# A change to a kernel

A Trainium2 kernel in raw Bass. Each change is traced through the code before it is run; then its result is given, and at the end why.

## The inputs

From the reference program:

~~~python
D_MODEL = 1024
BATCH = 1
SEQ = 512
DEPTH = 2
N_MIXERS = 2
N_POOL_GROUPS = 4
POOL_GROUP = D_MODEL // N_POOL_GROUPS
POOL_WINDOWS = (2, 4, 8, 16)
N_HEADS = 16
QK_NOPE = 64
QK_ROPE = 32
V_HEAD = 64
Q_LORA = D_MODEL // 4
KV_LORA = D_MODEL // 8
ROPE_THETA = 10000.0
D_FF = 11 * D_MODEL // 4
Q_BLOCK = 128
EPS = 1e-6
N_MOD = 9
N_POOL_LAYERS = (DEPTH + 1) // 2
N_MLA_LAYERS = DEPTH // 2
ATTN_SCALE = (QK_NOPE + QK_ROPE) ** -0.5
HEAD_DIM = 64
SB_HEADS = 8
SB_WIDTH = SB_HEADS * HEAD_DIM
NSA_HEADS = 8
NSA_KV_HEADS = 2
NSA_GROUP = NSA_HEADS // NSA_KV_HEADS
NSA_WIDTH = NSA_HEADS * HEAD_DIM
NSA_KV_WIDTH = NSA_KV_HEADS * HEAD_DIM
NSA_BRANCHES = 3
CMP_LEN = 32
CMP_STRIDE = 16
CMP_HIDDEN = 256
SEL_BLOCK = 64
SEL_TOP_N = 8
WINDOW = 512
NORM_EPS = 1e-6
FORCED_BONUS = 1e4
NEG_INF = -1e30
N_IN = 4 * SB_WIDTH + NSA_WIDTH + 6 * NSA_KV_WIDTH + NSA_BRANCHES * NSA_HEADS + NSA_WIDTH + 2 * D_MODEL
_drawn_inputs = setup_inputs
def setup_inputs(seed=0):
    out = dict(first_inputs(seed))
    for name, value in second_inputs(seed + 1).items():
        if name != "x":
            out[name + "_2"] = value
    return out
def setup_inputs(seed=0):
    import zlib
    import numpy as np
    out = dict(_drawn_inputs(seed))
    spreads = {}
    factors = {'pool_b': 3.956,
     'mla_q_norm': 6.183,
     'norm_g_2': 8.0,
     'q_norm_g_2': 8.0,
     'k_norm_g_2': 8.0,
     'cmp_pe_2': 8.0,
     'cmp_b1_2': 8.0}
    for name, (base, spread) in spreads.items():
        noise = np.random.default_rng([zlib.crc32(name.encode()), seed]).standard_normal(out[name].shape)
        drawn = base * np.exp(spread * noise) if base else spread * noise
        out[name] = __import__('jax').numpy.asarray(drawn.astype(out[name].dtype))
    for name, factor in factors.items():
        out[name] = (out[name] * factor).astype(out[name].dtype)
    return out
~~~

## The kernel

This version passes the check below. Parts that the changes do not touch are left out, as marked.

~~~python
# ... lines 1 to 4 stand in the diff
ALU = mybir.AluOpType
ACT = mybir.ActivationFunctionType
AXX = mybir.AxisListType.X
F32 = mybir.dt.float32
F32R = mybir.dt.float32r
I32 = mybir.dt.int32
P = 128
D = 1024
S = 512
NC = D // P
FF = 2816
NF = FF // P
UNIT = NC * P
RAW, RING, LEAD = 2, 4, 2
PAIRS = (NF - 2) // 2
HALF = S // 2
HEADS = 16
EPS = 1e-6
ATTN_SCALE = 96 ** -0.5
# ... lines 24 to 30 left out
        self.sem, self.values, self.planned, self.given = sem, {}, 0, 0
# ... lines 32 to 39 left out
    def at(self, label):
        return self.values[label]
    def give(self, instruction, label):
        self.given += 1
        assert self.values[label] == self.given, (label, self.values[label], self.given)
        instruction.then_inc(self.sem, 1)
# ... lines 46 to 48 left out
class Buffer:
    def __init__(self, tile, sem):
        self.tile, self.sem, self.count, self.free = tile, sem, 0, None
    def plan(self):
        self.count += 16
        return self.count
class Chain:
    def __init__(self, engine, sem):
        self.engine, self.sem, self.n = engine, sem, 0
# ... lines 58 to 67 left out
        self.at, self.n = {}, 0
    def add(self, name, n):
        self.at[name] = self.n
# ... lines 71 to 81 left out
def kernel_program(nc, stream, ada, xT, params, consts, constsr, pool_band, mla_rope, rope_cst,
                   pos, w2, held, out, NU):
    col = param_columns()
    with ExitStack() as ctx:
        top = [(nc.sbuf_base + 63) // 64 * 64]
        def at(name, shape, dt=F32):
            size = 4 * int(np.prod(shape[1:]))
            made = nc.alloc_sbuf_tensor_at(name, shape, dt, offset=top[0])
            top[0] += (size + 31) // 32 * 32
            return made
# ... lines 92 to 128 left out
        U, T2, T3, T4 = range(4)
        top[0] = region
        t_hi = at("t_hi", [P, 4, 4, HALF], F32R)
        t_base = top[0]
        t_lo = at("t_lo", [P, 4, 4, HALF], F32R)
        t_sum = nc.alloc_sbuf_tensor_at("t_sum", [P, 4, 4, HALF], F32, offset=t_base)
# ... lines 135 to 137 left out
        h_full = nc.alloc_sbuf_tensor_at("h_full", [P, NC, S], F32, offset=a_base + 8 * 4 * S)
# ... lines 139 to 183 left out
        def sem(name):
            return ctx.enter_context(nc.semaphore(name))
# ... lines 186 to 220 left out
        full = Signal(sem("h_in_full"))
        combined = Signal(sem("combined"))
        combined_hi = Signal(sem("combined_hi"))
        combined_lo = Signal(sem("combined_lo"))
        summed = Signal(sem("weights_summed"))
# ... lines 226 to 231 stand in the diff
        def bank(g):
            return psum[:, g % 4]
        class Cursor:
            u, g, d, r, added = 0, 4, 0, 0, 0
        cur = Cursor()
        source, home, negated = {}, {}, set()
        def plan_loads(first, end):
            for u in range(first, end):
# ... lines 240 to 259 left out
        FFNS = ("ffn0", "ffn1", "ffn2", "ffn3")
        def plan_pre(L):
            if L in FULL:
# ... lines 263 to 270 left out
                for signal in (roots, inverses, spread):
                    signal.plan((L, "pre"))
# ... lines 273 to 276 left out
        def plan_post(L):
# ... lines 278 to 284 left out
            for which in ("r", "s"):
                for signal in (roots, inverses, spread):
                    signal.plan((F, which))
            for c in range(NC):
                x_ready.plan((L, c))
        def plan_ffn(L):
            u, g = own[L, "u"], own[L, "g"] = cur.u, cur.g
            plan_pre(L)
# ... lines 293 to 299 stand in the diff
                cur.g += 1
            for q in range(2):
                value.plan((L, "silu", q))
                evac.plan(("g", g + 2 * q))
                evac.values["g", g + 2 * q + 1] = evac.planned
# ... lines 305 to 315 left out
            for j in range(PAIRS):
# ... lines 317 to 370 left out
        def split_hi(act, u):
            if u >= own["units"]:
                return
            tile, ready, count = source[u]
            act.wait_ge(ready, count)
            if u >= RING:
                act.wait_ge(prod.sem, prod.at(("u", u - RING)))
            act.activation(w_hi[:, u % RING], tile, ACT.Copy,
                           scale=-1.0 if u in negated else 1.0).then_inc(hi_ready, 1)
        def split_lo(dve, u, early=False):
            if not early and (own["by_gpsimd"] <= u < own["ffn3", "u"] + LEAD or u >= own["by_gpsimd_2"] - LEAD):
                return
            if u == own["ffn3", "u"] + LEAD:
# ... lines 384 to 386 left out
            if u in negated:
                op = dve.scalar_tensor_tensor(out=w_lo[:, u % RING], in0=source[u][0], scalar=-1.0, in1=low,
                                              op0=ALU.mult, op1=ALU.subtract)
            else:
                op = dve.tensor_tensor(w_lo[:, u % RING], source[u][0], low, ALU.subtract)
            op.then_inc(lo_ready, 1)
        def low_gpsimd(pool, u):
            pool.wait_ge(hi_ready, u + 1)
            pool.tensor_tensor(w_lo[:, u % RING], source[u][0], w_hi[:, u % RING].bitcast(F32),
                               ALU.subtract).then_inc(lo_ready, 1)
        def lows_gpsimd(pool, first, end):
            pool.wait_ge(lo_ready, first)
            for u in range(first, end):
# ... lines 400 to 405 left out
        def three_passes(pe, dst, weights, moving, first=True, last=True, skip=False):
# ... lines 407 to 421 left out
        def dense_first(pe, L, u, g, units, lag=0):
# ... lines 423 to 452 left out
        class Preload:
            count = 0
        def preload(act, function):
            if Preload.count:
                act.wait_ge(preloaded, Preload.count)
            act.activation(warm[:], eps[:, 0:1], function).then_inc(preloaded, 1)
            Preload.count += 1
        WIDE = 64
        def column_sums(pe, squares, b, place, first=False):
# ... lines 462 to 468 left out
        def keep_busy(pe, b, count):
            for _ in range(count):
# ... lines 471 to 477 left out
        def first_squares_act(act):
            for c in range(NC):
                if c % 2 == 0:
                    act.wait_ge(x_loaded[c // 2], 16)
                sq_ready.give(act.activation(square_tiles[c], X[:, c], ACT.Square, scale=1.0 / 32), ("ffn0", "pre", c))
                if c == 3:
                    act.wait_ge(row_spread, 1)
                    act.activation(silu_row[:, 0:S], psum[:, 0], ACT.Copy)
                    act.activation(silu_row[:, S:D], psum[:, 1], ACT.Copy).then_inc(row_ready, 1)
# ... lines 487 to 489 left out
            dve.wait_ge(sq_ready.sem, sq_ready.at(("ffn0", "pre", 0)))
            for c in range(1, NC):
                dve.wait_ge(sq_ready.sem, sq_ready.at(("ffn0", "pre", c)))
# ... lines 493 to 503 left out
        def gathered_pe(pe, L):
            for part, c in enumerate((NC - 2, NC - 1)):
                pe.wait_ge(x_squares.sem, x_squares.at((L, "pre", c)))
                sums.give(column_sums(pe, sq[:, part], 4, 0, first=(part == 0)), (L, "pre", c))
        def gather_dve(dve, order, L, c):
# ... lines 509 to 513 left out
            elif c < NC - 1:
# ... lines 515 to 530 left out
        def pre_act(act, L, shift=None, between=None):
            for c in range(NC):
                act.wait_ge(scaled.sem, scaled.at((L, c)))
                if shift is None:
                    op = act.activation(h_hi[:, c], tb[:, c % 2], ACT.Copy)
                else:
                    op = act.activation(h_hi[:, c], tb[:, c % 2], ACT.Identity, bias=mod[:, shift, c:c + 1])
                part_hi.give(op, (L, c))
# ... lines 539 to 546 stand in the diff
                if L in FFNS:
                    dve.wait_ge(full.sem, full.at((L, c - 2)))
            scaled.give(dve.scalar_tensor_tensor(out=tb[:, c % 2], in0=X[:, c], scalar=columns[:, c:c + 1],
                                                 in1=psum[:, 5], op0=ALU.mult, op1=ALU.mult), (L, c))
        def low_dve(dve, L, c, shift):
            dve.wait_ge(part_hi.sem, part_hi.at((L, c)))
            if shift is None:
                op = dve.tensor_tensor(h_lo[:, c], tb[:, c % 2], h_hi[:, c].bitcast(F32), ALU.subtract)
            else:
                op = dve.scalar_tensor_tensor(out=h_lo[:, c], in0=tb[:, c % 2], scalar=mod[:, shift, c:c + 1],
                                              in1=h_hi[:, c].bitcast(F32), op0=ALU.add, op1=ALU.subtract)
            h_ready.give(op, (L, c))
        def column_dve(dve, own_order, to, gains, index, weight=1.0):
            dve.wait_ge(mod_biased, index - 1)
            own_order.step(dve.scalar_tensor_tensor(out=to[:], in0=mod[:, index], scalar=1.0, in1=gains,
# ... lines 562 to 564 left out
        def pre_dve(dve, L, columns, shift=None):
# ... lines 566 to 571 left out
        def post_chunk_act(act, L, n, g, y, scale=1.0 / 32, bias=0.0):
# ... lines 573 to 587 left out
            act.activation(to_y, bank(g + n), ACT.Square, scale=scale, bias=bias).then_inc(sq_ready.sem, 1)
            if units_ahead:
                split_hi(act, ahead(L) + 1)
            act.activation(to_z, y(n), ACT.Square, scale=1.0 / 32).then_inc(sq_ready.sem, 1)
# ... lines 592 to 714 left out
        def columns_act(act, c):
            g = col.at["norm_g"] + c
            act.wait_ge(mod_blocks, c + 1)
            act.activation(acol[:, c:c + 1], mod[:, 1, c:c + 1], ACT.Identity, scale=par[:, g:g + 1],
                           bias=par[:, g:g + 1]).then_inc(columns_made, 1)
            made = c + 1 + sum(e < c for e in SHIFT_BY_PE)
            if c in SHIFT_BY_PE:
                b = col.at["ada_b"] + c
                act.wait_ge(shift_sums, SHIFT_BY_PE.index(c) + 1)
# ... lines 724 to 726 left out
            else:
                act.wait_ge(shift_by_dve, c - sum(e < c for e in SHIFT_BY_PE) + 1)
            act.wait_ge(columns_made, made)
        def first_chunk_act(act, c):
            act.wait_ge(scaled.sem, scaled.at(("ffn0", c)))
            part_hi.give(act.activation(h_hi[:, c], h_full[:, c], ACT.Identity, scale=acol[:, c:c + 1],
                                        bias=mod[:, 0, c:c + 1]), ("ffn0", c))
            full.give(act.activation(h_full[:, c], h_full[:, c], ACT.Identity, scale=acol[:, c:c + 1],
                                     bias=mod[:, 0, c:c + 1]), ("ffn0", c))
        def dot_dve(dve, row, j, n):
            b = col.at["ada_b"] + NC * j + n
            return dve.tensor_tensor_reduce(out=row, in0=row, in1=silu_row[:], op0=ALU.mult, op1=ALU.add, scale=1.0,
# ... lines 739 to 745 left out
        def first_scale_dve(dve, c):
            scaled.give(dve.tensor_tensor(h_full[:, c], X[:, c], psum[:, 5], ALU.mult), ("ffn0", c))
        def first_low_dve(dve, c):
            dve.wait_ge(part_hi.sem, part_hi.at(("ffn0", c)))
            dve.wait_ge(full.sem, full.at(("ffn0", c)))
            h_ready.give(dve.tensor_tensor(h_lo[:, c], h_full[:, c], h_hi[:, c].bitcast(F32), ALU.subtract), ("ffn0", c))
        def first_chunks_dve(dve, u0):
            dve.wait_ge(spread.sem, spread.at(("ffn0", "pre")))
# ... lines 754 to 780 left out
        POST = {"ffn0": (gains(0, 0), 2, 0.5, "pool"), "pool": (gains(0, 1), 5, 1.0, "ffn1"),
                "ffn1": (gains(0, 2), 8, 0.5, "ffn2"), "ffn2": (gains(1, 0), 11, 0.5, "mla"),
                "mla": (gains(1, 1), 14, 1.0, "ffn3"), "ffn3": (gains(1, 2), 17, 0.5, ("hy", 0))}
        PRE = {"pool": (gains(0, 1), 3), "ffn1": (gains(0, 2), 6), "ffn2": (gains(1, 0), 9),
               "mla": (gains(1, 1), 12), "ffn3": (gains(1, 2), 15)}
# ... lines 786 to 788 left out
        def post_columns(dve, own_order, L):
            own_gains, gate, weight, after = POST[L]
            column_dve(dve, own_order, bcol, own_gains(1), gate, weight)
            if L not in FFNS:
# ... lines 793 to 797 left out
                column_dve(dve, own_order, acol, next_gains(0), shift + 1)
        def follow(dve, own_order, L, y):
            after = POST[L][3]
            if after in PRE:
                post_dve(dve, own_order, L, y, after, acol, PRE[after][1])
# ... lines 803 to 823 stand in the diff
            return [tile[:, 2 * k + odd, HALF * second:HALF * second + HALF] for k in range(4)]
        def moving_h(odd, second):
            return list(zip(halves_of(h_hi, odd, second), halves_of(h_lo, odd, second)))
        def moving_t(x):
            return [(t_hi[:, x, k], t_lo[:, x, k]) for k in range(4)]
# ... lines 829 to 832 left out
        def pair_pe(pe, L, j):
            u = own[L, j]
            of_a, of_b, of_c = pair_banks(j)
            def product(r, b, moving, first):
                pe.wait_ge(lo_ready, u + r + 1)
                for half in range(2):
                    mm = three_passes(pe, psum[:, b, HALF * half:HALF * half + HALF],
# ... lines 840 to 842 left out
            def bank_free(name):
                if j >= 2:
                    pe.wait_ge(joined.sem, joined.at((L, j - 2, name)))
                elif j == 1:
# ... lines 847 to 850 left out
            if j == 0:
                pe.wait_ge(combined_lo.sem, combined_lo.at((L, U)))
            product(1, of_c, moving_t(U), True)
            pe.wait_ge(snap.sem, snap.at((L, j, "p1")))
            if j == 0:
                pe.wait_ge(combined_lo.sem, combined_lo.at((L, T2)))
            product(2, of_b, moving_t(T2), False)
# ... lines 858 to 860 left out
            if j == 0:
                pe.wait_ge(combined_lo.sem, combined_lo.at((L, T3)))
            product(4, of_b, moving_t(T3), False)
            product(5, of_c, moving_h(1, 1), False)
            pe.wait_ge(snap.sem, snap.at((L, j, "u3")))
            if j == 0:
                pe.wait_ge(combined_lo.sem, combined_lo.at((L, T4)))
            product(6, of_b, moving_t(T4), False)
        def first_chunks_pe(pe, L, u0, g0):
# ... lines 870 to 878 left out
            for c in range(NC):
# ... lines 880 to 884 left out
                for m in range(2, 4):
                    for late_c in late.get(c, ()):
# ... lines 887 to 889 left out
        def ffn_pe(pe, L):
# ... lines 891 to 904 left out
            for j in range(PAIRS):
                pair_pe(pe, L, j)
            u1, g1 = own[L, "down"], own[L, "gd"]
            for k in range(24):
# ... lines 909 to 913 left out
                if m == 0:
                    free_bank(pe, g1 + n)
                    if n == 1:
                        pe.wait_ge(joined.sem, joined.at((L, PAIRS - 1, "m1")))
# ... lines 918 to 923 left out
        def keep_act(act, L, j, name, r, until):
# ... lines 925 to 928 left out
            snap.give(act.activation(kept(name), psum[:, b], ACT.Copy), (L, j, name))
# ... lines 930 to 933 left out
        def a_hi_act(act, L, i):
            act.wait_ge(prod.sem, prod.at(("u", own[L, PAIRS - 1] + A_HI_AFTER[i])))
# ... lines 936 to 939 left out
            a_hi_ready.give(act.activation(a_two_hi(i), a_two(i), ACT.Copy, scale=-1.0 if i else 1.0), (L, i))
        def a_lo_dve(dve, L, i):
            dve.wait_ge(a_hi_ready.sem, a_hi_ready.at((L, i)))
            a_ready.give(dve.scalar_tensor_tensor(out=a_two_lo(i), in0=a_two(i), scalar=-1.0 if i else 1.0,
                                                  in1=a_two_hi(i).bitcast(F32), op0=ALU.mult, op1=ALU.subtract),
                         (L, i))
        def pair_act(act, L, j):
            u, final = own[L, j], j == PAIRS - 1
# ... lines 948 to 967 left out
            if final:
                a_hi_act(act, L, 5)
            split_hi(act, u + 9)
            gate_act(act, L, j, 1)
            if final:
# ... lines 973 to 979 stand in the diff
            if L == "ffn0":
                preload(act, ACT.Silu)
# ... lines 982 to 989 stand in the diff
            combine_hi_act(act, L, U)
            for q in range(2):
                split_hi(act, u0 + 4 + q)
                combine_hi_act(act, L, (T2, T3)[q])
                act.wait_ge(prod.sem, prod.at(("g", g0 + 2 * q)))
                value.give(act.activation(ta[:, q], bank(g0 + 2 * q), ACT.Silu), (L, "silu", q))
            split_hi(act, u0 + 6)
            combine_hi_act(act, L, T4)
            for j in range(PAIRS):
# ... lines 999 to 1011 left out
        def sum_1_dve(dve, L, j):
            if j < PAIRS:
# ... lines 1014 to 1016 left out
        def sum_2_dve(dve, L, j):
            if j < PAIRS:
# ... lines 1019 to 1031 left out
        def products_dve(dve, L, j):
            q = 2 + 2 * j
            dve.wait_ge(value.sem, value.at((L, j, 2)))
            joined.give(dve.tensor_tensor(a[:, q:q + 2, HALF:S], two(ta[:, 1]), two(sq[:, 1]), ALU.mult), (L, j, "m2"))
            dve.wait_ge(prod.sem, prod.at(("u", own[L, j] + 6)))
            joined.give(dve.tensor_tensor(a[:, q:q + 2, 0:HALF], two(ta[:, 0]), two(psum[:, pair_banks(j)[1]]),
                                          ALU.mult), (L, j, "m1"))
        def pair_dve(dve, L, j):
            u, final = own[L, j], j == PAIRS - 1
# ... lines 1041 to 1051 left out
            if j == 0:
                combine_lo_dve(dve, L, T4)
# ... lines 1054 to 1071 left out
        def combine_u_dve(dve, L):
            even = h_full[:, 0:NC:2]
            dve.wait_ge(full.sem, full.at((L, NC - 2)))
            combined.give(dve.tensor_tensor(t_sum[:, U], even[:, :, 0:HALF], even[:, :, HALF:S], ALU.subtract), (L, U))
        def combine_dve(dve, L):
            even, odd = (h_full[:, side:NC:2] for side in range(2))
            first, second = slice(0, HALF), slice(HALF, S)
            if L != "ffn0":
                combine_u_dve(dve, L)
            dve.wait_ge(full.sem, full.at((L, NC - 1)))
            if L in ("ffn0", "ffn3"):
                sum_1_dve(dve, L, 0)
# ... lines 1084 to 1092 stand in the diff
        def plain_dve(dve, L, q):
            g = own[L, "g"] + 2 * q
            dve.wait_ge(value.sem, value.at((L, "silu", q)))
            dve.wait_ge(prod.sem, prod.at(("g", g + 1)))
            evac.give(dve.tensor_tensor(a[:, q], ta[:, q], bank(g + 1), ALU.mult), ("g", g))
        def ffn_dve(dve, own_order, L, gains, mods):
            u0, g0 = own[L, "u"], own[L, "g"]
# ... lines 1100 to 1102 left out
            split_lo(dve, u0 + 4)
            split_lo(dve, u0 + 5)
            sum_2_dve(dve, L, 0)
            combine_lo_dve(dve, L, T2)
            plain_dve(dve, L, 0)
# ... lines 1108 to 1115 stand in the diff
            products_dve(dve, L, PAIRS - 1)
            a_lo_dve(dve, L, 6)
            a_lo_dve(dve, L, 7)
            post_columns(dve, own_order, L)
            for k in range(24):
# ... lines 1121 to 1124 left out
                ada_down_dve(dve, L, k)
                if k == 23 and L == "ffn1":
                    sum_1_dve(dve, "ffn2", 0)
                if k == 21:
                    next_columns(dve, own_order, L)
# ... lines 1130 to 1135 stand in the diff
                pool.wait_ge(summed.sem, summed.at((L, j, 1)))
                pool.dma_start(xr[:, 0], stream[home[L, j, "a11"][2]], accum_op=ALU.add).then_inc(added, 16)
        def ada_piece(pool, t):
            if t == 2 * NC:
                pool.wait_ge(shift_by_dve, NC - len(SHIFT_BY_PE))
            else:
# ... lines 1142 to 1162 stand in the diff
                fetch(sp, u)
                fetch(sp, u + 1)
            if L == "ffn3":
                fetch(sp, u + 2)
                fetch(sp, u + 3)
# ... lines 1168 to 1170 left out
            if L not in ("ffn0", "ffn3"):
                fetch(sp, u + 2)
                fetch(sp, u + 3)
            for j in range(PAIRS):
# ... lines 1175 to 1181 left out
        def pool_pe(pe, L):
            u, g = own[L, "u"], own[L, "g"]
            for group in range(4):
# ... lines 1185 to 1190 left out
                for t in range(4):
                    tok = slice(t * P, (t + 1) * P)
# ... lines 1193 to 1201 left out
            for c in range(NC):
# ... lines 1203 to 1206 left out
                feat = slice(c * P, (c + 1) * P)
                for t in range(4):
# ... lines 1209 to 1216 left out
                    if t in (0, 3):
                        edge = slice(0, EDGE) if t == 0 else slice(S - EDGE, S)
# ... lines 1219 to 1223 left out
        def pool_act(act, L, before):
# ... lines 1225 to 1228 left out
            for n in range(8):
                if n == 4:
                    act.wait_ge(stage_loaded, 16)
                    part_hi.give(act.activation(band_hi[:], band[:], ACT.Copy), (L, "band"))
# ... lines 1233 to 1241 left out
        def pool_dve(dve, own_order, L):
            b, scale = col.at["pool_b"], col.at["pool_scale"]
            u, g = own[L, "u"], own[L, "g"]
            def low(n):
                pair, t = divmod(n, 4)
                cols = slice(512 * pair, 512 * pair + 512)
# ... lines 1248 to 1251 left out
            own_order.link(dve.tensor_tensor(pool_col[:, 0], bcol[:], par[:, scale:scale + NC], ALU.mult))
            own_order.step(dve.tensor_scalar(pool_col[:, 1], par[:, scale:scale + NC], 1.0 / 32, None, ALU.mult))
            scaled.give(dve.tensor_tensor(pool_col[:, 2], pool_col[:, 1], par[:, b:b + NC], ALU.mult), (L, "columns"))
            dve.wait_ge(part_hi.sem, part_hi.at((L, "band")))
            edges = (slice(EDGE, 2 * EDGE), slice(P, P + EDGE))
            own_order.link(dve.tensor_tensor(band_lo[:, 0], band[:, 0, :, edges[0]],
                                             band_hi[:, 0, :, edges[0]].bitcast(F32), ALU.subtract))
            h_ready.give(dve.tensor_tensor(band_lo[:, 1], band[:, 2, :, edges[1]],
                                           band_hi[:, 2, :, edges[1]].bitcast(F32), ALU.subtract), (L, "band"))
# ... lines 1261 to 1264 left out
            sum_1_dve(dve, "ffn1", 0)
# ... lines 1266 to 1269 left out
        def plan_softmax(L, A):
            for k in range(4 * A["tasks"]):
                for signal in (scores, peak, probs, probs_scaled, turned, turned_hi, turned_lo):
                    signal.plan((L, k))
        def softmax_pe(pe, L, A, extra):
# ... lines 1275 to 1282 left out
            def turn(k):
# ... lines 1284 to 1287 left out
                elif A["bank7"] != "mla" and k == 1:
# ... lines 1289 to 1299 left out
            for k in range(last):
# ... lines 1301 to 1304 left out
                if k >= 4 and k % 4:
                    values_pe(pe, L, A, k // 4 - 1, A["parts"].get(k % 4, ()))
# ... lines 1307 to 1311 left out
        def values_pe(pe, L, A, t, passes):
# ... lines 1313 to 1318 left out
            for n_pass in passes:
                wi, mi = A["passes"][n_pass]
                for j in range(n):
                    q, count = A["start"](t, j), n * n_pass + j
                    mm = pe.matmul(dst[:, q:S], A["values"](t, j)[wi],
                                   A["moving"](mi, t, P, j), start=(first and count == 0),
                                   stop=(final and count == len(A["passes"]) * n - 1), skip_group_check=True)
            if len(A["passes"]) - 1 in passes:
                prod.give(mm, ("pv", L, t))
        def softmax_act(act, L, A, extra):
            last = 4 * A["tasks"]
            def hi(k):
# ... lines 1331 to 1336 left out
                turned_hi.give(act.activation(
                    A["place"](0, t, rows, n, i),
                    psum[0:rows, 6 + k % 2, 0:n * P].rearrange("p (a n) -> p a n", n=P), ACT.Copy), (L, k))
# ... lines 1340 to 1356 left out
        def softmax_dve(dve, order, L, A, extra):
# ... lines 1358 to 1367 left out
            def scale(k):
# ... lines 1369 to 1377 left out
            def lo(k):
# ... lines 1379 to 1382 left out
                turned_lo.give(dve.tensor_tensor(
                    A["place"](1, t, rows, n, i), psum[0:rows, 6 + k % 2, 0:n * P].rearrange("p (a n) -> p a n", n=P),
                    A["place"](0, t, rows, n, i).bitcast(F32), ALU.subtract), (L, k))
# ... lines 1386 to 1388 left out
            for k in range(last):
                maximum(k + 1)
                scale(k)
# ... lines 1392 to 1404 left out
        def evac_split_act(act, g, hi, factor=1.0):
            act.wait_ge(prod.sem, prod.at(("g", g)))
            evac_hi.give(act.activation(hi, bank(g), ACT.Copy, scale=factor), g)
        def evac_split_dve(dve, g, hi, lo, factor=1.0):
            dve.wait_ge(evac_hi.sem, evac_hi.at(g))
            evac.give(dve.scalar_tensor_tensor(out=lo, in0=bank(g), scalar=factor, in1=hi.bitcast(F32),
                                               op0=ALU.mult, op1=ALU.subtract), ("g", g))
# ... lines 1412 to 1438 left out
        def plan_mla(L):
# ... lines 1440 to 1450 left out
            for n in ("nq", "nkv"):
                for signal in (sums, roots, inverses, spread):
                    signal.plan((L, n))
# ... lines 1454 to 1472 left out
            for c in range(4):
                for signal in (sums, scaled, part_hi, h_ready):
                    signal.plan((L, "rot", c))
# ... lines 1476 to 1494 left out
            for k in range(4 * HEADS):
# ... lines 1496 to 1500 left out
                kind = {(0, 0): "q", (0, 2): "k", (1, 0): "v"}.get((t % 2, i))
# ... lines 1502 to 1521 left out
        def mla_scores(pe, t, i, dst):
            q, ev = slice(i * P, (i + 1) * P), own["mla", "events"]
# ... lines 1524 to 1546 left out
        HALVES = (slice(0, 64), slice(64, P))
        ROPE_ROWS = {0: (64, 64), 1: (32, 32), 2: (96, 64), 3: (0, 32)}
        def mla_extra(L):
            def product(pe, kind, p):
# ... lines 1551 to 1556 left out
                elif kind == "k":
                    mm = three_passes(pe, bank(g), unit_blocks(u, [p]), [(kv_hi[:], kv_lo[:])])
                else:
                    for j in range(4):
                        tok = slice(j * P, (j + 1) * P)
# ... lines 1562 to 1564 left out
            def heads(kind, p):
                hi, lo = (qt_hi, qt_lo) if kind == "q" else (kt_hi, kt_lo)
                return [(slice(64 * side, 64 * side + 64), (2 * p + side) % 4, hi, lo) for side in range(2)]
            def values_view(g):
                return bank(g).rearrange("p (a b n) -> p a b n", a=4, b=2)
            def high(act, kind, p):
# ... lines 1571 to 1573 left out
                if kind == "v":
# ... lines 1575 to 1577 left out
                    evac_hi.give(act.activation(vt_hi[:, p % 2, :, 0:3:2, :], values_view(g), ACT.Copy), g)
                elif kind == "pv":
                    evac_split_act(act, g, on_hi[:, p])
                else:
                    act.wait_ge(prod.sem, prod.at(("g", g)))
                    for side, (rows, slot, hi, _) in enumerate(heads(kind, p)):
                        op = act.activation(hi[rows, slot], bank(g)[rows], ACT.Copy,
                                            scale=ATTN_SCALE if kind == "q" else 1.0)
                    evac_hi.give(op, g)
            def low(dve, kind, p):
# ... lines 1588 to 1592 left out
                if kind == "v":
                    op = dve.tensor_tensor(vt_lo[:, p % 2, :, 0:3:2, :], values_view(g),
                                           vt_hi[:, p % 2, :, 0:3:2, :].bitcast(F32), ALU.subtract)
                else:
                    for rows, slot, hi, lo in heads(kind, p):
                        op = dve.scalar_tensor_tensor(out=lo[rows, slot], in0=bank(g)[rows],
                                                      scalar=ATTN_SCALE if kind == "q" else 1.0,
                                                      in1=hi[rows, slot].bitcast(F32), op0=ALU.mult,
                                                      op1=ALU.subtract)
                evac.give(op, ("g", g))
            def run(eng, who, k, phase=0):
# ... lines 1604 to 1606 left out
                elif k == 4 * HEADS:
                    if who != "pe":
                        todo = [("pv", 7)]
                else:
# ... lines 1611 to 1614 left out
                    if who == "pe":
                        kind = {(0, 0): "q", (0, 2): "k", (1, 0): "v"}.get(at_)
                    else:
                        kind = {(0, 2): "q", (0, 3): "k", (1, 1): "v"}.get(at_)
# ... lines 1619 to 1626 left out
                for kind, p in todo:
                    if who == "pe":
                        product(eng, kind, p)
                    elif who == "act":
# ... lines 1631 to 1696 left out
        def split_value_act(act, label, src, hi, factor=1.0):
            act.wait_ge(scaled.sem, scaled.at(label))
            part_hi.give(act.activation(hi, src, ACT.Copy, scale=factor), label)
        def split_value_dve(dve, label, src, hi, lo):
            dve.wait_ge(part_hi.sem, part_hi.at(label))
            h_ready.give(dve.tensor_tensor(lo, src, hi.bitcast(F32), ALU.subtract), label)
        def mla_act(act, order, L):
            u, g = own[L, "u"], own[L, "g"]
            def zeros(c):
                tile = (qt_hi, qt_lo, kt_hi, kt_lo)[c // 2]
                rows, first = ((slice(96, 128), 0), (slice(0, 32), 1))[c % 2]
                act.activation(tile[rows, first:4:2], ones[rows, 0:1].unsqueeze(2).broadcast_to((32, 2, S)), ACT.Copy, scale=0.0)
            pre_act(act, L, 12, between=zeros)
            for tile in (vt_hi, vt_lo):
                op = act.activation(tile[:, :, :, 1, :].rearrange("p a b n -> p (a b) n"),
                                    ones[:, 0:1].unsqueeze(2).broadcast_to((P, 8, 64)), ACT.Copy, scale=0.0)
# ... lines 1713 to 1715 left out
            for c in range(3):
                act.wait_ge(evac.sem, evac.at(("g", g + c)))
                sq_ready.give(act.activation((sq[:, 0], sq[:, 1], ta[:, 0])[c], lat[:, c], ACT.Square,
                                             scale=1.0 / 16 if c < 2 else P ** -0.5), (L, "n", c))
# ... lines 1720 to 1727 left out
            for rows, first in ((slice(64, 96), 0), (slice(32, 64), 1)):
                op = act.activation(kt_hi[rows, first:4:2], tb[rows, 1:2].broadcast_to((32, 2, S)), ACT.Copy)
# ... lines 1730 to 1752 left out
        def mla_dve(dve, order, L):
# ... lines 1754 to 1776 left out
            for rows, first in ((slice(64, 96), 0), (slice(32, 64), 1)):
                op = dve.tensor_tensor(kt_lo[rows, first:4:2], tb[rows, 1:2].broadcast_to((32, 2, S)),
                                       kt_hi[rows, first:4:2].bitcast(F32), ALU.subtract)
# ... lines 1780 to 1923 left out
        MERGE_FIRST = [0]
        for kind, _, _ in MERGE:
            MERGE_FIRST.append(MERGE_FIRST[-1] + MERGE_LENGTH[kind])
        MERGE_UNITS, MERGE_STEP = 20, MERGE_FIRST[-1] // 96
# ... lines 1928 to 1942 left out
        def plan_hybrid(l):
# ... lines 1944 to 1973 left out
            for k in range(16):
                for signal in (zs, logs, softplus, exponent, weights, weights_lo):
                    signal.plan((L, k))
# ... lines 1977 to 2025 left out
            for signal in (std_ready, rstd_ready):
                signal.plan((L, "n"), (L, "n", 6))
# ... lines 2028 to 2090 left out
        def natural_pe(pe, u, g, per_unit, width, units_of, between=None):
            for m in range(units_of):
# ... lines 2093 to 2097 left out
                for t in range(4):
                    tok = slice(t * P, (t + 1) * P)
# ... lines 2100 to 2109 left out
        def sb_blocks(L, m):
            h, e = divmod(m, 2)
            if e == 0:
                return [(3, slice(3 * P, S), 4 + h % 2, 0), (2, slice(2 * P, S), 4 + h % 2, P)]
            g = own[L, "sbg", 0] + h // 2 + (2 if h % 2 else 0)
            return [(1, slice(P, S), 6 + h % 2, 0), (0, slice(0, S), g % 4, 0)]
        def sb_spans(L, m):
            blocks_of = sb_blocks(L, m)
            if m % 2 == 0:
                return [(psum[:, blocks_of[0][2], 0:3 * P], slice(0, 3 * P))]
            return [(psum[:, b, 0:S - j * P], slice(SB_AT[j], SB_AT[j] + S - j * P)) for j, _, b, _ in blocks_of]
        def sb_all(m):
            return slice(0, 3 * P) if m % 2 == 0 else slice(3 * P, SB_ALL)
# ... lines 2123 to 2126 left out
        def sb_pe(pe, L):
            def z(m):
# ... lines 2129 to 2138 left out
                for j, q, b, at_ in sb_blocks(L, m):
                    keys = slice(j * P, (j + 1) * P)
# ... lines 2141 to 2147 left out
            def accumulate(m):
                pe.wait_ge(softplus.sem, softplus.at((L, m)))
                for j, q, b, at_ in sb_blocks(L, m):
                    for jj in range(j, 4):
                        dst = psum[:, b, at_ + (jj - j) * P:at_ + S - j * P]
                        for part in (sp_hi, sp_lo):
                            mm = pe.matmul(dst, crr[:, R_NEGTRI if jj == j else R_NEGONES],
                                           part[:, m // 2 % 2, SB_AT[jj]:SB_AT[jj] + S - jj * P],
                                           start=False, stop=True, skip_group_check=True)
                exponent.give(mm, (L, m))
            def values(h):
# ... lines 2159 to 2165 left out
                for wi, mi in ((0, 0), (1, 0), (0, 1)):
                    for j in range(4):
                        v = (va_hi, va_lo)[wi][:, j, h // 2, h % 2:h % 2 + 2, :].rearrange("p a n -> p (a n)")
                        span = slice(SB_AT[j], SB_AT[j] + S - j * P)
# ... lines 2170 to 2182 left out
        def sb_act(act, order, L):
            def exps(m):
                if m < 16:
# ... lines 2186 to 2191 left out
                    order.link(act.activation(sb_t[:, sb_all(m)], sb_t[:, sb_all(m)], ACT.Exp, scale=-1.0))
# ... lines 2193 to 2220 left out
        def sb_out_act(act, L, p):
            act.wait_ge(evac.sem, evac.at(("g", own[L, "sbg", p])))
            part_hi.give(act.activation(ya_hi[:, p], rstd[:], ACT.Copy), (L, "ya", p))
        def sb_dve(dve, order, L):
            def softpluses(m):
# ... lines 2226 to 2234 left out
                softplus.give(dve.tensor_tensor(lo, t, hi.bitcast(F32), ALU.subtract), (L, m))
            def split_weights(m):
# ... lines 2237 to 2242 left out
                if m % 4 == 3:
                    spans = [slice(spans[0].start, WT_LAST), slice(WT_LAST, SB_ALL)]
                for n, span in enumerate(spans):
                    op = dve.tensor_tensor(weights_low(h, span), sb_w[:, span], wt_hi[h % 2][:, span].bitcast(F32),
                                           ALU.subtract)
# ... lines 2248 to 2342 left out
        def merge_act(act, L, k):
            for f in merge_ends(k - 1):
# ... lines 2345 to 2348 left out
                if kind == "ga":
                    if i >= 2:
                        act.wait_ge(filled.sem, filled.at((L, MERGE.index(("a", i - 2, unit - i % 2 - 1)))))
# ... lines 2352 to 2370 left out
        def merge_dve(dve, L, k):
            for f in merge_ends(k - 1):
                kind, i, unit = MERGE[f]
                if kind == "a":
                    dve.wait_ge(prod.sem, prod.at(("f", L, f)))
                    dve.wait_ge(gated.sem, gated.at((L, MERGE.index(("ga", i, unit - 2 + i % 2)))))
                    filled.give(dve.scalar_tensor_tensor(out=merged_a(i), in0=sq[:, i % 2], scalar=1.0,
                                                         in1=merge_bank(f), op0=ALU.add, op1=ALU.mult), (L, f))
            for f in range(len(MERGE)):
                if f == 0 or MERGE[f - 1][2] != MERGE[f][2]:
                    part = k - 1 - MERGE_FIRST[f] // MERGE_STEP
# ... lines 2382 to 3041 left out
        def _(sp):
# ... lines 3043 to 3070 left out
        def _(pool):
# ... lines 3072 to 3086 left out
        def _(pe):
# ... lines 3088 to 3097 left out
        def _(act):
# ... lines 3099 to 3116 left out
        def _(dve):
# ... lines 3118 to 3145 left out
def hybrid_units(units, blocks, w_in, cmp_w1, w_up_a, w_up_b, w_out):
# ... lines 3147 to 3158 left out
    def by_rows(m, per):
# ... lines 3160 to 3162 left out
        for k in range(0, NC, per):
            part = b[k:k + per].transpose(1, 0, 2).reshape(P, -1)
# ... lines 3165 to 3178 left out
def constants():
# ... lines 3180 to 3199 left out
    for g, w in enumerate((2, 4, 8, 16)):
        first, end = np.maximum(pos - w // 2, 0), np.minimum(pos + w // 2, S)
# ... lines 3202 to 3217 left out
def kernel(x, c, ada_w, ada_b, norm_g, ffn_w_in, ffn_w_out, pool_w, pool_b, pool_scale, mla_w_in,
# ... lines 3219 to 3235 left out
    def ffn_units(layer, sub):
        w_in, w_out = a_(ffn_w_in)[layer, sub], a_(ffn_w_out)[layer, sub]
        gate, up = blocks(w_in[:, :FF]), blocks(w_in[:, FF:])
        first = units(np.stack([gate, up], 1)[:2])
# ... lines 3240 to 3242 left out
        second = np.concatenate([units(down[n]) for n in range(NC)])
# ... lines 3244 to 3282 left out
~~~

## The check

Each version is built for the chip and then run in the instruction-level simulator with its race detector on. The run must end, and the outputs must be finite and agree with the reference within bounds. A version can fail by a data race, a semaphore race, a deadlock, NaN or inf, wrong values, a read of memory that it has not written, or a refusal by the build. The simulator fills memory that was never written with NaN and refuses most reads of bytes that still belong to an earlier tile.

## Change 1, to the kernel above

~~~diff
--- before.py
+++ after.py
@@ -1,4 +1,5 @@
 from contextlib import ExitStack
+from itertools import islice
 import numpy as np
 import concourse.bass as bass
 from concourse import mybir
@@ -226,6 +227,7 @@
         added = sem("weights_added")
         snap = Signal(sem("products_kept"))
         joined = Signal(sem("products_joined"))
+        parts_negated, odd_added, t2_added = sem("parts_negated"), sem("odd_added"), sem("t2_added")
         a_hi_ready = Signal(sem("a_hi_ready"))
         a_ready = Signal(sem("a_ready"))
         own = {}
@@ -293,7 +295,7 @@
             for c in range(NC):
                 full.plan((L, c))
             for x in (U, T2, T3, T4):
-                for signal in (combined, combined_hi, combined_lo):
+                for signal in (combined,) * (x in (U, T2)) + (combined_hi, combined_lo):
                     signal.plan((L, x))
             for m in range(4):
                 plan_unit(cur.g)
@@ -539,8 +541,16 @@
                 if L in FFNS:
                     full.give(act.activation(h_full[:, c], tb[:, c % 2], ACT.Identity, bias=mod[:, shift, c:c + 1]),
                               (L, c))
+                    if c:
+                        negate_act(act, L, c - 1)
                 if between is not None:
                     between(c)
+            if L in FFNS:
+                negate_act(act, L, NC - 1)
+        def negate_act(act, L, c):
+            x, part = ((T3, slice(HALF, S)), (T4, slice(0, HALF)))[c % 2]
+            act.wait_ge(full.sem, full.at((L, c)))
+            act.activation(t_sum[:, x, c // 2], h_full[:, c, part], ACT.Copy, scale=-1.0).then_inc(parts_negated, 1)
         def scale_dve(dve, L, c, columns):
             if c >= 2:
                 dve.wait_ge(h_ready.sem, h_ready.at((L, c - 2)))
@@ -803,21 +813,20 @@
             else:
                 g = col.at["norm_g_2"]
                 post_dve(dve, own_order, L, y, after, par[:, g:g + 8], None)
-        ADA = {"ffn0": range(2, 8), "ffn1": range(8, 13), "ffn2": range(13, 18), "ffn3": ()}
+        ROWS = {"ffn0": (16, 64), "ffn1": (64, 100), "ffn2": (100, 136), "ffn3": (136, 144)}
         SHIFT_BY_PE = (0, 1, 3, 5)
-        FIRST_ROWS = {"ffn0": 2, "ffn1": 0, "ffn2": 0}
+        FIRST_ROWS = {"ffn0": 2, "ffn1": 0, "ffn2": 0, "ffn3": 0}
+        PAIR_ROWS = {"ffn0": range(9), "ffn1": range(1, 9), "ffn2": range(1, 9), "ffn3": range(1, 5)}
         DOWN_ROWS = {"ffn0": (0, 1, 1, 1, 1, 1, 1, 2, 1, 1, 2, 2, 1, 2, 1, 2, 2, 1, 2, 1, 2, 0, 0, 0),
-                     "ffn1": (0, 1, 1, 1, 1, 1, 1, 1, 1, 1, 2, 1, 1, 1, 1, 1, 1, 2, 1, 1, 1, 0, 0, 0)}
-        DOWN_ROWS["ffn2"] = DOWN_ROWS["ffn1"]
+                     "ffn1": (0,) + 20 * (1,) + 3 * (0,), "ffn2": (0,) + 20 * (1,) + 3 * (0,), "ffn3": 24 * (0,)}
         def ada_blocks_dve(dve, L, first, count):
-            for t in range(NC * ADA[L][0] + first, NC * ADA[L][0] + first + count):
+            for t in range(ROWS[L][0] + first, ROWS[L][0] + first + count):
                 ada_block_dve(dve, t)
         def ada_pair_dve(dve, L, j, m):
-            if ADA[L] and j < PAIRS - 1:
-                ada_blocks_dve(dve, L, FIRST_ROWS[L] + 2 * j + m, 1)
+            if j in PAIR_ROWS[L]:
+                ada_blocks_dve(dve, L, FIRST_ROWS[L] + 2 * PAIR_ROWS[L].index(j) + m, 1)
         def ada_down_dve(dve, L, k):
-            if ADA[L]:
-                ada_blocks_dve(dve, L, FIRST_ROWS[L] + 2 * (PAIRS - 1) + sum(DOWN_ROWS[L][:k]), DOWN_ROWS[L][k])
+            ada_blocks_dve(dve, L, FIRST_ROWS[L] + 2 * len(PAIR_ROWS[L]) + sum(DOWN_ROWS[L][:k]), DOWN_ROWS[L][k])
         def pair_banks(j):
             return (0, 2, 1) if j % 2 else (7, 4, 5)
         def halves_of(tile, odd, second):
@@ -973,7 +982,12 @@
                 a_hi_act(act, L, 6)
                 a_hi_act(act, L, 7)
         def combine_hi_act(act, L, x):
-            act.wait_ge(combined.sem, combined.at((L, x)))
+            if x == T3:
+                act.wait_ge(odd_added, 16 * (FFNS.index(L) + 1))
+            elif x == T4:
+                act.wait_ge(t2_added, 16 * (FFNS.index(L) + 1))
+            else:
+                act.wait_ge(combined.sem, combined.at((L, x)))
             combined_hi.give(act.activation(t_hi[:, x], t_sum[:, x], ACT.Copy), (L, x))
         def ffn_act(act, L, shift):
             u0, g0 = own[L, "u"], own[L, "g"]
@@ -982,8 +996,12 @@
                 for c in range(NC):
                     columns_act(act, c)
                     first_chunk_act(act, c)
+                    if c >= 4:
+                        for e in {4: range(4)}.get(c, (c - 1,)):
+                            negate_act(act, L, e)
                     if c < 2:
                         split_hi(act, u0 + 2 + c)
+                negate_act(act, L, NC - 1)
             else:
                 pre_act(act, L, shift)
                 preload(act, ACT.Silu)
@@ -1084,9 +1102,6 @@
             dve.wait_ge(combined.sem, combined.at((L, U)))
             combined.give(dve.tensor_tensor(t_sum[:, T2], t_sum[:, U], odd[:, :, second], ALU.add), (L, T2))
             combine_lo_dve(dve, L, U)
-            combined.give(dve.tensor_tensor(t_sum[:, T3], odd[:, :, second], even[:, :, second], ALU.subtract), (L, T3))
-            dve.wait_ge(combined.sem, combined.at((L, T2)))
-            combined.give(dve.tensor_tensor(t_sum[:, T4], t_sum[:, T2], odd[:, :, first], ALU.subtract), (L, T4))
         def combine_lo_dve(dve, L, x):
             dve.wait_ge(combined_hi.sem, combined_hi.at((L, x)))
             combined_lo.give(dve.tensor_tensor(t_lo[:, x], t_sum[:, x], t_hi[:, x].bitcast(F32), ALU.subtract), (L, x))
@@ -1108,8 +1123,7 @@
             split_lo(dve, u0 + 6)
             combine_lo_dve(dve, L, T3)
             plain_dve(dve, L, 1)
-            if ADA[L]:
-                ada_blocks_dve(dve, L, 0, FIRST_ROWS[L])
+            ada_blocks_dve(dve, L, 0, FIRST_ROWS[L])
             for j in range(PAIRS):
                 pair_dve(dve, L, j)
             u1, g1 = own[L, "down"], own[L, "gd"]
@@ -1130,6 +1144,13 @@
                 if k % 3 == 2:
                     post_chunk_dve(dve, own_order, L, k // 3, g1, y_ffn)
             follow(dve, own_order, L, y_ffn)
+        def add_odd(pool, L):
+            pool.wait_ge(parts_negated, NC * (FFNS.index(L) + 1))
+            pool.wait_ge(full.sem, full.at((L, NC - 1)))
+            pool.dma_start(t_sum[:, T3], h_full[:, 1:NC:2, HALF:S], accum_op=ALU.add).then_inc(odd_added, 16)
+        def add_t2(pool, L):
+            pool.wait_ge(combined.sem, combined.at((L, T2)))
+            pool.dma_start(t_sum[:, T4], t_sum[:, T2], accum_op=ALU.add).then_inc(t2_added, 16)
         def add_weights(pool, L, j):
             if j < PAIRS:
                 pool.wait_ge(*own[L, j, "a21"])
@@ -1142,21 +1163,24 @@
                 pool.wait_ge(mod_blocks, t - 1 - NC)
             pool.dma_start(ada_raw[:, t % 2], ada[t]).then_inc(ada_loaded[t % 2], 16)
         def ffn_pool(pool, L):
-            add_weights(pool, L, 0)
-            t = ADA[L][0] * NC + (0 if L == "ffn0" else 2) if ADA[L] else 18 * NC
-            if ADA[L]:
-                for _ in range(FIRST_ROWS[L] + (2 if L == "ffn0" else 0)):
-                    ada_piece(pool, t)
-                    t += 1
+            if L in ("ffn0", "ffn3"):
+                add_odd(pool, L)
+                add_weights(pool, L, 0)
+            else:
+                add_weights(pool, L, 0)
+                add_odd(pool, L)
+            add_t2(pool, L)
+            end = ROWS[L][1] if L in ("ffn2", "ffn3") else ROWS[L][1] + 2
+            pieces = iter(range(ROWS[L][0] + (0 if L in ("ffn0", "ffn3") else 2), end))
+            for t in islice(pieces, FIRST_ROWS[L] + (2 if L in ("ffn0", "ffn3") else 0)):
+                ada_piece(pool, t)
             for j in range(PAIRS):
-                if ADA[L] and j < PAIRS - 1:
-                    ada_piece(pool, t)
-                    ada_piece(pool, t + 1)
-                    t += 2
+                if j in PAIR_ROWS[L]:
+                    for t in islice(pieces, 2):
+                        ada_piece(pool, t)
                 add_weights(pool, L, j + 1)
-            if ADA[L]:
-                for t in range(t, min((ADA[L][-1] + 1) * NC + 2, 18 * NC)):
-                    ada_piece(pool, t)
+            for t in pieces:
+                ada_piece(pool, t)
         def ffn_sp(sp, L):
             u = own[L, "u"]
             if L != "ffn0":
~~~

### Trace

1. The diff in order.
- `islice` is imported. Three raw semaphores are made: `parts_negated`, `odd_added`, `t2_added`.
- `plan_ffn` plans `combined` only for U and T2. `combined_hi` and `combined_lo` keep all four.
- `pre_act` and `ffn_act` gain `negate_act`, ScalarE writes into `t_sum[:, T3]` and `t_sum[:, T4]`.
- `ADA` becomes `ROWS` with `PAIR_ROWS`, and `DOWN_ROWS` changes.
- `combine_hi_act` waits on the DMA semaphores for T3 and T4.
- `combine_dve` loses the VectorE computation of T3 and T4.
- `add_odd` and `add_t2` are accumulating DMAs on the gpsimd queue. `ffn_pool` is reordered.

2. Are the values the same? Old T3 = odd second half minus even second half. `negate_act` for even c writes `-h_full[:, c, HALF:S]` to T3 slot c // 2, and `add_odd` adds `h_full[:, 1:NC:2, HALF:S]`. For odd c it writes `-h_full[:, c, 0:HALF]` to T4, and `add_t2` adds `t_sum[:, T2]`. Both formulas match. Shapes are [P, 4, 256] on both sides of each DMA. Source and destination are F32, and accumulation is issued from gpsimd, where the Trainium skill's DMA page requires it.

3. Does `parts_negated` reach its count? In ffn0, c=4 negates 0 to 3, c=5 gives 4, c=6 gives 5, c=7 gives 6, and the tail gives 7: eight. In `pre_act`, c=1 negates 0, c=7 negates 6, and the tail negates 7: eight. The waits are 8, 16, 24 and 32, as `NC * (FFNS.index(L) + 1)` gives. `odd_added` and `t2_added` rise by 16 once per FFN, with waits 16, 32, 48 and 64. The counts close.

4. Do the row counts agree? ffn0 needs 64 - 16 = 48. First rows give 2, nine pairs give 18, and the down rows sum to 28, so 48. ffn1 and ffn2 take 16 + 20 = 36 each. ffn3 takes four pairs, 8 rows, 136 to 143. Pool pieces for ffn1 are 66 to 101, for ffn2 102 to 135, and for ffn3 136 to 143, with two taken first and six in pairs. Each piece is issued once.

5. Are modulation columns early enough? ffn0 ends at row 63, which completes index 7; the pool layer and ffn1's pre-step need up to 7. ffn1 starts with index 8 and ends at row 99, so index 11 is complete for ffn2. ffn2 ends at 135, completing index 16 for mla and ffn3. Index 17 is rows 136 to 143, made in ffn3's pairs before `post_columns`. No column comes late on the printed lines.

6. Is the DMA read of `h_full` by `add_odd` protected? `h_full` starts at chunk 8 of `a`, by `offset=a_base + 8 * 4 * S`. `products_dve` writes `a[:, q:q + 2]` with q = 2 + 2j, reaching chunk 8 at j = 3. Before that, ScalarE waits `odd_added` in `combine_hi_act(act, L, T3)`, and VectorE waits `combined_hi` for T3 in `combine_lo_dve(dve, L, T3)`, ahead of the pair loop. That orders the read before the overwrite.

7. Now the T2 read. The allocation says `t_base = top[0]`, then `t_lo = at("t_lo", ...)`, then `t_sum` with `offset=t_base`. `at` places a tile at `top[0]`, so `t_lo` and `t_sum` begin at the same byte. Both are [P, 4, 4, HALF] with 4-byte elements, so each slot is 4 * 256 * 4 = 4096 bytes per partition. Slot T2 = 1 is bytes 4096 to 8191 from `t_base` in both. Writing `t_lo[:, T2]` therefore destroys `t_sum[:, T2]`.

8. Who reads and writes those bytes in ffn0?
- VectorE writes `t_sum[:, T2]` and gives `combined` (L, T2).
- ScalarE reads it for `t_hi[:, T2]` and gives `combined_hi` (L, T2).
- The gpsimd queue waits `combined.at((L, T2))` and issues `pool.dma_start(t_sum[:, T4], t_sum[:, T2], accum_op=ALU.add)`, whose completion raises `t2_added`.
- VectorE runs `combine_lo_dve(dve, L, T2)`, which waits only `combined_hi.at((L, x))` and writes `t_lo[:, T2]`.
In the old code the T4 subtraction had read `t_sum[:, T2]` and stood earlier on the VectorE queue than this write. The hunk removes that reader and puts a DMA in its place.

9. Could another wait place the VectorE write after the DMA? The only printed wait on `t2_added` is in `combine_hi_act` for x == T4. ScalarE reaches it after U, T2, T3, both `Silu` activations and `split_hi(act, u0 + 6)`. The first event VectorE takes from beyond it comes inside `pair_dve` at j = 0, where `combine_lo_dve(dve, L, T4)` also uses `combined_hi` for T4, well after the T2 low part. `split_lo(dve, u0 + 5)` uses a high part that ScalarE makes between its T2 and T3 copies, before the `t2_added` wait.

10. Could `sum_2_dve(dve, L, 0)` close it through `added`? Its wait is left out. A wait on `added` for pair 0 would be met by `add_weights(pool, L, 0)`, issued before `add_t2` in both branches of `ffn_pool`. Pair 1's additions are issued after `add_t2`, and they wait for `summed` of pair 1, which VectorE gives only after the T2 low part. Lines 1100 to 1102 are unchanged, so they cannot name the new semaphore `t2_added`.

11. Is the overlap also real in time? `combined` T2 releases both ScalarE and the gpsimd queue. The latter may still be waiting for eight negations and issuing `add_odd` and the pair-0 weight additions, while ScalarE needs one activation copy to release VectorE. The read may begin after the overwrite, in which case T4 would take the residual rather than the sum. The same pair of accesses recurs in ffn1, ffn2 and ffn3.

12. Remaining places. `add_t2` cannot overtake `add_odd`'s wait on all negations, so its destination has been written first. T3 and T4 low writes come after the DMA completions through ScalarE. The U low write touches only slot 0, and neither DMA reads U. The gpsimd queue does not wait on anything held behind `odd_added` on the printed lines, so no cycle appears. Earlier occupants of the T3 and T4 bytes are in lines left out; no claim rests on them.

13. Weighing: the counts, formulas and rows hold. The unordered pair is `add_t2`'s DMA read of `t_sum[:, T2]` against VectorE's write of `t_lo[:, T2]` over the same 4096 bytes per partition. It is present on every schedule and is first met in ffn0. Wrong values could follow, but the race detector should report first. The forecast is a data race.

Verdict before the run: it fails with a data race (chance of passing: 4 in 100).

### Result

The version failed with a data race.

~~~text
RaceCondition: Single-core race (core 0)
WRITE(t_lo_77) without proper synchronization with prior op READ(t_sum_78) that updates t2_added to 16, but this WRITE only waited on t2_added >= 0. The prior op is SDMA packets on SWDGE queue 0 (qPoolDynamic) engines 0,1,2,3,4,5,6,7,8,9,10,11,12,13,14,15 (#2 on engine 0).
Prior Instruction I-1221 :  PL DMACopy wait:S[combined]>=2 out=[dt.float32@t_sum_78_set+3072:[[4096, 128], [1, 1024]]] in=[dt.float32@t_sum_78_set+1024:[[4096, 128], [1, 1024]]] queue=qPoolDynamic mode=Copy oob_is_err=True cce_op=AluOpType.add single_packet=False ant_dge_precooked=False  update:S[t2_added]+=16
Current Instruction I-25893 : DVE TensorTensor wait:S[combined_hi]>=2 out=[dt.float32r@t_lo_77_set+1024:[[4096, 128], [1, 1024]]] in=[dt.float32@t_sum_78_set+1024:[[4096, 128], [1, 1024]], dt.float32@t_hi_76_set+1024:[[4096, 128], [1, 1024]]] op=AluOpType.subtract  update:S[combined_lo]++1
~~~

## Trying a fix

Steps 7 and 8 found this. I-1221 is `add_t2` reading `t_sum[:, T2]` at element 1024, and I-25893 is the `t_lo[:, T2]` write, waiting only `combined_hi` >= 2. VectorE needs `t2_added` at 16 per FFN before that write.

~~~diff
--- before.py
+++ after.py
@@ -1104,4 +1104,6 @@
             combine_lo_dve(dve, L, U)
         def combine_lo_dve(dve, L, x):
+            if x == T2:
+                dve.wait_ge(t2_added, 16 * (FFNS.index(L) + 1))
             dve.wait_ge(combined_hi.sem, combined_hi.at((L, x)))
             combined_lo.give(dve.tensor_tensor(t_lo[:, x], t_sum[:, x], t_hi[:, x].bitcast(F32), ALU.subtract), (L, x))
~~~

The full count of 16, 32, 48 or 64 puts each DMA read before the overwrite. No cycle shows: the negations, `combined` for T2 and `sum_2_dve(dve, L, 0)` all precede the new wait, and the next increment of `t2_added` follows it. The remaining risk is a hidden race where the earlier ScalarE negations meet former occupants of T3 and T4 bytes in later layers, on left-out lines. A pass is more likely than not. Chance of passing: 77 in 100.

The patched version read memory that it had not written, or went out of bounds.

~~~text
RuntimeError: Attempt to read data for sbuf tensor silu_row_87 (id: 44) accessed memory that's potentially conflicting with
  - on_lo_116 (line 90, 
~~~

### A second try, on top of the first

The t_lo_77 race no longer shows; another fault that it hid now does. The message, cut inside the line after on_lo_116, says that a read of silu_row_87 touches bytes conflicting with `on_lo`, a tile that mla's `evac_split_act(act, g, on_hi[:, p])` pairs with. VectorE reads `silu_row` for every row. Old `ADA` ended at index 17 in ffn2, 18 * 8 = 144 rows, before mla. The change's `ROWS` leaves 136 to 143 to ffn3, after mla has likely written `on_lo`. All rows must end in ffn2, so ffn1 and ffn2 take 40 each: 16 in pairs, 24 in the down part, and ffn3 none. Recomputing or moving `silu_row` would need left-out lines. Step 4 counted these rows but not their tile's lifetime.

~~~diff
--- before.py
+++ after.py
@@ -814,10 +814,11 @@
                 g = col.at["norm_g_2"]
                 post_dve(dve, own_order, L, y, after, par[:, g:g + 8], None)
-        ROWS = {"ffn0": (16, 64), "ffn1": (64, 100), "ffn2": (100, 136), "ffn3": (136, 144)}
+        ROWS = {"ffn0": (16, 64), "ffn1": (64, 104), "ffn2": (104, 144), "ffn3": (144, 144)}
         SHIFT_BY_PE = (0, 1, 3, 5)
         FIRST_ROWS = {"ffn0": 2, "ffn1": 0, "ffn2": 0, "ffn3": 0}
-        PAIR_ROWS = {"ffn0": range(9), "ffn1": range(1, 9), "ffn2": range(1, 9), "ffn3": range(1, 5)}
+        PAIR_ROWS = {"ffn0": range(9), "ffn1": range(1, 9), "ffn2": range(1, 9), "ffn3": range(0)}
         DOWN_ROWS = {"ffn0": (0, 1, 1, 1, 1, 1, 1, 2, 1, 1, 2, 2, 1, 2, 1, 2, 2, 1, 2, 1, 2, 0, 0, 0),
-                     "ffn1": (0,) + 20 * (1,) + 3 * (0,), "ffn2": (0,) + 20 * (1,) + 3 * (0,), "ffn3": 24 * (0,)}
+                     "ffn1": (0,) + 4 * (1, 1, 1, 1, 2) + 3 * (0,),
+                     "ffn2": (0,) + 4 * (1, 1, 1, 1, 2) + 3 * (0,), "ffn3": 24 * (0,)}
         def ada_blocks_dve(dve, L, first, count):
             for t in range(ROWS[L][0] + first, ROWS[L][0] + first + count):
~~~

No row is left for ffn3, so `silu_row` is not read after mla. The pool queue issues 66 to 105 in ffn1, 106 to 143 in ffn2 and nothing in ffn3, matching the blocks in order, and these layer boundaries are the original ones. The run likely reached ffn3's pairs without another race, which speaks for the negations. What remains is a fault in ffn3's later part or the hybrid layer, so a pass is likely. Chance of passing: 87 in 100.

The patched version passed the check.

The last run ended within bounds, on the simulator only and not on a chip. With both patches the faults are cured. Given up are ffn3's eight rows, a part of the change, and the overlap of VectorE's T2 low part with the DMA. "reads `silu_row` for every row" is too wide: `SHIFT_BY_PE` leaves four rows to PE. The write of `on_lo` in mla was a guess at left-out lines. The first patched run had the wait alone; no run had the row split alone.

## Why change 1 failed

Before the change the T4 subtraction read `t_sum[:, T2]` ahead of the overwrite on VectorE's own strict FIFO queue, and the check reported no race there. A DMA reader has no place in that queue, so the overwriting engine must learn that the DMA is complete, here by a wait for the full completion count, directly or through a signal given after such a wait. That is the Trainium skill's DMA page; the overlap comes from the code.

The second fault has another rule: the simulator refuses most reads of a tile's bytes once a later tile has written those bytes, unless they are written anew through the first tile before that read. The old row split ended in ffn2, before mla, and so kept `silu_row` out of use afterwards. The simulator's refusal shows that `silu_row` and `on_lo` conflict. The message does not name the layer of the read; the pass after ffn3's rows were moved bears out that it was one of them.

A chip could be harmed too. T4 could take T2's low residual in place of the sum, since no hardware order links VectorE to the DMA engines. The actual timing is not run.

The trace in hindsight. Steps 7 to 9 decided the first fault: same bytes, the DMA read, and no VectorE wait on `t2_added`. Step 11 is false where it says gpsimd "may still be waiting for eight negations" while ScalarE "needs one activation copy". All eight negations stand ahead of `combine_hi_act(act, L, U)` on ScalarE's in-order queue, so they are finished by the T2 copy; what can still delay the read is the work of `add_odd`, pair 0's weight additions and the transfer itself. Steps 4 and 5 count the rows and the deadlines of their columns correctly, but do not ask whether `silu_row` still holds its bytes in ffn3. The patched version had to move those eight rows back before mla. Step 10 faced left-out waits and argued that none could name the new semaphore; the message confirms it. Step 6 also assumes that `a` begins at `a_base`, which is not printed. Step 12 is false where it says that the gpsimd queue waits on nothing held behind `odd_added`: in ffn0 `ada_piece` for piece 18 waits `mod_blocks` for row 16, which VectorE makes only after `combine_lo_dve(dve, L, T3)`. No cycle follows, because `add_odd` is issued before that wait.

To carry over. When a computation that read an aliased buffer moves from the overwriting engine's queue to a DMA, check that the overwriter learns that the DMA is complete, as here by a wait for the full completion count, itself or through a signal given after such a wait, and does not merely wait for a signal that another reader gives without it. When work moves to a later layer, check also that every tile it reads still owns its bytes there.
